# A change to a kernel

A Trainium2 kernel in Tile for eight cores. Each change is traced through the code before it is run; then its result is given, and at the end why.

## The inputs

From the reference program:

~~~python
D_MODEL = 1024
BATCH = 1
SEQ = 512
DEPTH = 2
CHUNK = 64
N_META = 16
N_HEADS_A = 8
HEAD_DIM = 64
D_A = N_HEADS_A * HEAD_DIM
N_IDX_HEADS = 8
IDX_DIM = HEAD_DIM
TOPK_MAX = 256
POOL_WINDOWS = (2, 4, 8, 16)
N_POOL_GROUPS = len(POOL_WINDOWS)
D_B = D_MODEL // 2
POOL_GROUP_DIM = D_B // N_POOL_GROUPS
Q_BLOCK = 128
ROPE_THETA = 10000.0
EPS = 1e-6
NEG_INF = -1e30
IN_WIDTHS = (D_A, HEAD_DIM, HEAD_DIM, D_A, D_B, D_B, N_IDX_HEADS * IDX_DIM, IDX_DIM, N_IDX_HEADS, 2 * D_MODEL)
D_IN = sum(IN_WIDTHS)
kernel_name = 'hybrid_dsa_pool_gated_block'
_drawn_inputs = setup_float32
def setup_float32(seed: int = 0) -> dict:
    key = jax.random.key(0)
    ks = jax.random.split(key, 12)
    def nrm(k, shape, scale):
        return scale * jax.random.normal(k, shape, jnp.float32)
    return {
        'x': nrm(ks[0], (BATCH, SEQ, D_MODEL), 1.0),
        'meta_tokens': nrm(ks[1], (N_META, D_MODEL), 1.0),
        'norm_gain': 1.0 + nrm(ks[2], (DEPTH, D_MODEL), 0.05),
        'w_in': nrm(ks[3], (DEPTH, D_MODEL, D_IN), D_MODEL ** -0.5),
        'q_norm_gain': 1.0 + nrm(ks[4], (DEPTH, HEAD_DIM), 0.05),
        'k_norm_gain': 1.0 + nrm(ks[5], (DEPTH, HEAD_DIM), 0.05),
        'pool_w': nrm(ks[6], (DEPTH, N_POOL_GROUPS, POOL_GROUP_DIM, POOL_GROUP_DIM), POOL_GROUP_DIM ** -0.5),
        'pool_b': nrm(ks[7], (DEPTH, D_B), 0.02),
        'pool_scale': 1.0 + nrm(ks[8], (DEPTH, D_B), 0.1),
        'w_branch_a': nrm(ks[9], (DEPTH, D_A, D_MODEL), D_A ** -0.5),
        'w_branch_b': nrm(ks[10], (DEPTH, D_B, D_MODEL), D_B ** -0.5),
        'w_out': nrm(ks[11], (DEPTH, D_MODEL, D_MODEL), D_MODEL ** -0.5),
    }
def setup_float32(seed=0):
    import zlib
    import numpy as np
    out = dict(_drawn_inputs(seed))
    spreads = {}
    factors = {'q_norm_gain': 8.0, 'k_norm_gain': 8.0, 'pool_b': 6.016}
    for name, (base, spread) in spreads.items():
        noise = np.random.default_rng([zlib.crc32(name.encode()), seed]).standard_normal(out[name].shape)
        drawn = base * np.exp(spread * noise) if base else spread * noise
        out[name] = jnp.asarray(drawn.astype(out[name].dtype))
    for name, factor in factors.items():
        out[name] = (out[name] * factor).astype(out[name].dtype)
    return out
def setup_inputs():
    return {k: jnp.asarray(v).astype(jnp.bfloat16) for k, v in setup_float32(0).items()}
~~~

## The kernel

This version passes the check below. Parts that the changes do not touch are left out, as marked.

~~~python
import ml_dtypes
import numpy as np
from concourse import mybir
import concourse.bass as bass
from concourse.dve_ops import TENSOR_TENSOR_REDUCE_ADD_MAX
BF = mybir.dt.bfloat16
F16 = mybir.dt.float16
F32 = mybir.dt.float32
F32R = mybir.dt.float32r
A = mybir.AluOpType
AF = mybir.ActivationFunctionType
GROUPS = [list(range(8))]
NT = 80
EPS = 1e-6
def input_shard_spec():
    return {"x": (None, ("core_a", "core_b", "hbm"), None)}
def _core_tables():
    inv = (1.0 / (np.float32(10000.0) ** (np.arange(0, 64, 2, dtype=np.float32) / np.float32(64)))).astype(np.float32)
    tab = np.zeros((8, 128, 160 + 264), np.float32)
    for c in range(8):
        pos = np.concatenate([16 + 64 * c + np.arange(64), np.arange(16)]).astype(np.float32)
        ang = (pos[:, None] * inv[None, :]).astype(np.float32)
# ... lines 23 to 31 left out
def _common_tables():
    ident = np.eye(128, dtype=np.float32)
    q = np.arange(128) % 64
    pair = (q[:, None] == q[None, :]).astype(np.float32)
    rot = np.zeros((128, 128), np.float32)
    for b in (0, 64):
        for d in range(32):
            rot[b + d + 32, b + d] = -1.0
            rot[b + d, b + d + 32] = 1.0
    rotd = np.zeros((128, 128), np.float32)
    rotd[0:64, 0:64] = rotd[0:64, 64:128] = rot[0:64, 0:64]
    sel_a, sel_b = pair.copy(), pair.copy()
    sel_a[64:], sel_b[:64] = 0.0, 0.0
    return np.concatenate([ident, sel_a, sel_b, rot, rotd], 1).astype(ml_dtypes.bfloat16)
def _pool_table():
    inv = np.zeros((4, 16), np.float32)
    for g, w in enumerate((2, 4, 8, 16)):
        inv[g] = 1.0 / np.minimum(np.arange(1, 17), w)
    return np.broadcast_to(inv.reshape(1, 64), (128, 64)).astype(np.float32)
def kernel(tc, ins, outs):
    nc = tc.nc
# ... lines 53 to 58 left out
    with (
        tc.sbuf_pool(name="const", bufs=1) as cst,
        tc.sbuf_pool(name="wts", bufs=1) as wp2,
        tc.sbuf_pool(name="wts1", bufs=1) as wp1,
        tc.sbuf_pool(name="work", bufs=1) as wk,
        tc.sbuf_pool(name="work2", bufs=2) as wk2,
        tc.psum_pool(name="pj", bufs=8) as ppj,
    ):
        w_in = ins["w_in"]
        xr = cst.tile([NT, 1024], BF, name="xr")
        nc.sync.dma_start(out=xr[0:64, :], in_=ins["x"][0])
        nc.sync.dma_start(out=xr[64:80, :], in_=ins["meta_tokens"][:, :])
        def wsrc(l, a, b):
            return w_in[l].rearrange("(k p) n -> p k n", p=128)[:, :, a:b]
        W = [dict(), dict()]
        def load_w(l, key, gate=None):
            d = W[l]
            def hold(t):
                if gate is not None:
                    nc.gpsimd.tensor_copy(t[0:1, 0, 0:1], gate[0:1, 1, 0:1])
            if key == "I":
                t = wp2.tile([128, 8, 584], BF, name="WI")
                hold(t)
                for hf in range(2):
                    nc.sync.dma_start(out=t[:, 4 * hf : 4 * hf + 4, :], in_=wsrc(l, 2176, 2760)[:, 4 * hf : 4 * hf + 4, :])
            elif key == "Q":
                t = wp2.tile([128, 8, 640], BF, name="WQ")
                hold(t)
                nc.sync.dma_start(out=t[:], in_=wsrc(l, 0, 640))
            elif key == "G":
                t = wp2.tile([128, 8, 512], BF, name="WG")
                hold(t)
                nc.sync.dma_start(out=t[:], in_=wsrc(l, 640, 1152))
            elif key == "U":
                t = wp2.tile([128, 8, 1024], BF, name="WU")
                hold(t)
                nc.sync.dma_start(out=t[:, :, 0:512], in_=wsrc(l, 1152, 1664))
                nc.sync.dma_start(out=t[:, :, 512:1024], in_=wsrc(l, 1664, 2176))
            elif key == "M":
                t = wp1.tile([128, 8, 2048], BF, name="WM")
                hold(t)
                for hf in (1, 0):
                    nc.sync.dma_start(out=t[:, :, 1024 * hf : 1024 * hf + 1024], in_=wsrc(l, 2760 + 1024 * hf, 3784 + 1024 * hf))
            elif key == "A":
                t = wp1.tile([128, 4, 1024], BF, name="WA")
                hold(t)
                nc.sync.dma_start(out=t[:], in_=ins["w_branch_a"][l].rearrange("(k p) n -> p k n", p=128))
            elif key == "B":
                t = wp1.tile([128, 4, 1024], BF, name="WB")
                hold(t)
                nc.sync.dma_start(out=t[:], in_=ins["w_branch_b"][l].rearrange("(k p) n -> p k n", p=128))
            elif key == "O":
                t = wp1.tile([128, 8, 1024], BF, name="WO")
                hold(t)
                nc.sync.dma_start(out=t[:], in_=ins["w_out"][l].rearrange("(k p) n -> p k n", p=128))
            d[key] = t
        sv0 = cst.tile([16, 128], BF, name="sv0")
        nc.sync.dma_start(out=sv0[:], in_=ins["norm_gain"].rearrange("l (k p) -> (l k) p", p=128))
        gb = cst.tile([128, 640], BF, name="gb")
        nc.scalar.dma_start(out=gb[:], in_=gtab[:, :])
        load_w(0, "I")
        sv = cst.tile([24, 128], BF, name="sv")
        nc.scalar.dma_start(out=sv[0:8, :], in_=ins["pool_b"].rearrange("l (k p) -> (l k) p", p=128))
        nc.scalar.dma_start(out=sv[8:16, :], in_=ins["pool_scale"].rearrange("l (k p) -> (l k) p", p=128))
        for i, nm in enumerate(("q_norm_gain", "k_norm_gain")):
            g = ins[nm]
            r = 16 + 4 * i
            for dup_ in range(2):
                o = 64 * dup_
                nc.scalar.dma_start(out=sv[r : r + 2, o : o + 64], in_=g[:, :])
                nc.scalar.dma_start(out=sv[r + 2 : r + 4, o : o + 32], in_=g[:, 32:64])
                nc.scalar.dma_start(out=sv[r + 2 : r + 4, o + 32 : o + 64], in_=g[:, 0:32])
        ct = cst.tile([128, 424], F32, name="ct")
        nc.sync.dma_start(out=ct[:], in_=ctab[bass.ds(pid_sp * 128, 128), :])
        load_w(0, "Q")
        pw = cst.tile([128, 8, 128], BF, name="pw")
        invt = cst.tile([128, 64], F32, name="invt")
        gf = cst.tile([128, 640], F32, name="gf")
        nc.vector.tensor_copy(gf[:], gb[:])
        idb, sel = gb[:, 0:128], (gb[:, 128:256], gb[:, 256:384])
        ident = gf[:, 0:128]
        rot = gf[:, 384:512]
        rotd = gf[0:64, 512:640]
        dup = gf[0:64, 128:256]
        invc = invt[:].rearrange("p (g t) -> p g t", g=4)
        cosT, sinT, vmask = ct[:, 0:80], ct[:, 80:160], ct[:, 160:424]
        id16 = cst.tile([128, 128], F16, name="id16")
        nc.vector.tensor_copy(id16[:], idb)
        onesr = cst.tile([128, 128], F32R, name="onesr")
        nc.vector.memset(onesr[:].bitcast(F32), 1.0 / 1024.0)
        blkr = cst.tile([128, 128], F32R, name="blkr")
# ... lines 150 to 152 left out
        ones1 = cst.tile([128, 1], F32, name="ones1")
        nc.vector.memset(ones1[:], 1.0)
        epsc = cst.tile([128, 1], F32, name="epsc")
        nc.vector.memset(epsc[:], EPS)
        QI = cst.tile([128, 8, 128], F32, name="QI")
        nc.gpsimd.memset(QI[:], 0.0)
        QB = cst.tile([128, 4, 160], F32, name="QB")
        nc.gpsimd.memset(QB[:], 0.0)
        U = cst.tile([128, 4, 112], F32, name="U")
        nc.gpsimd.memset(U[:], 0.0)
        ps = ppj.tile([128, 8, NT], BF, name="pj", tag="pj")
        for k in range(8):
            nc.tensor.transpose(ps[:, k, :], xr[:, k * 128 : (k + 1) * 128], idb[0:NT, 0:NT])
        xT = wk2.tile([128, 8, NT], F32, name="xT")
        nc.vector.tensor_copy(xT[:], ps[:])
        vec = cst.tile([128, 40], F32, name="vec")
        for o, n, t in ((0, 16, sv0), (16, 24, sv)):
            ps = ppj.tile([128, n], BF, name="pj", tag="pj")
            nc.tensor.transpose(ps[:], t[:], idb[0:n, 0:n])
            nc.vector.tensor_copy(vec[:, o : o + n], ps[:])
        for l in range(2):
            last = l == 1
            Wl = W[l]
            gain = vec[:, 8 * l : 8 * l + 8]
            def bc(ap, n):
                return ap.unsqueeze(1).broadcast_to([ap.shape[0], n, ap.shape[1]])
            sq = wk.tile([128, 8, NT], F32R, name="sq", tag="LS")
            nc.scalar.activation(out=sq[:], in_=xT[:], func=AF.Square)
            xg = wk.tile([128, 8, NT], F32, name="xg", tag="t25b")
            nc.vector.tensor_tensor(out=xg[:], in0=xT[:], in1=gain.unsqueeze(2).broadcast_to([128, 8, NT]), op=A.mult)
            ps = ppj.tile([128, NT], F32, name="pj", tag="pj")
            for k in range(8):
                nc.tensor.matmul(ps[:], lhsT=onesr[:], rhs=sq[:, k, :], start=k == 0, stop=k == 7)
            rstd = wk.tile([128, NT], F32, name="rstd")
            nc.scalar.activation(out=rstd[:], in_=ps[:], func=AF.Ln, bias=epsc[:])
            nc.scalar.activation(out=rstd[:], in_=rstd[:], func=AF.Exp, scale=-0.5)
            h32 = wk.tile([128, 8, NT], F32, name="h32", tag="t25a")
            hi = wk.tile([128, 8, NT], F16, name="hi")
            lo = wk.tile([128, 8, NT], F16, name="lo")
            for hf in range(2):
# ... lines 193 to 195 left out
                nc.vector.tensor_tensor(out=lo[:, s, :], in0=h32[:, s, :], in1=hi[:, s, :], op=A.subtract)
            def proj(out, lhs, n=NT, parts=(0, 1)):
                srcs = [(hi, lo)[i] for i in parts]
                tot = 8 * len(srcs)
                i = 0
                for src in srcs:
                    for k in range(8):
                        nc.tensor.matmul(out, lhsT=lhs(k), rhs=src[:, k, 0:n], start=i == 0, stop=i == tot - 1)
                        i += 1
            def cols(Wt, a, n):
                return lambda k: Wt[:, k, a : a + n]
            WI = Wl["I"]
            def kproj(Wt, a, name):
                ps0 = ppj.tile([64, NT], F32, name="pj", tag="pj")
                proj(ps0[:], cols(Wt, a, 64))
                raw = wk.tile([64, NT], F32, name="raw" + name)
                nc.scalar.copy(out=raw[:], in_=ps0[:])
                ps = ppj.tile([128, 2, NT], F32, name="pj", tag="pj")
                nc.tensor.matmul(ps[:, 0, :], lhsT=dup, rhs=raw[:], start=True, stop=True)
                nc.tensor.matmul(ps[:, 1, :], lhsT=rotd, rhs=raw[:], start=True, stop=True)
                return ps
            ps = kproj(WI, 512, "i")
            kr = wk.tile([128, 2, NT], F32, name="kr")
            nc.vector.tensor_tensor(out=kr[:, 0, :], in0=ps[:, 0, :], in1=cosT, op=A.mult)
            nc.vector.tensor_tensor(out=kr[:, 1, :], in0=ps[:, 1, :], in1=sinT, op=A.mult)
            kir = wk.tile([128, 40], F32, name="kir")
# ... lines 222 to 225 left out
            KI = wk.tile([128, 8, 32], F32, name="KI")
            with tc.collective(replica_groups=GROUPS, shared_outs=[KI[:]], sems=1) as cc:
                (recv,) = cc.sems
                cc.remote_dma_broadcast_einops(KI[:], kir[:, 0:32], remote_sem=recv, repeat="R p f -> S p R f")
                cc.wait_inc(recv, 16, acquire=[KI[:]])
            if l == 0:
                load_w(0, "U", gate=KI)
            ps = ppj.tile([128, 2, 4, 64], F32, name="pj", tag="pj")
            qir = wk.tile([128, 4, 64], F32, name="qir")
            for p in range(4):
                proj(ps[:, 0, p, :], cols(WI, 128 * p, 128), n=64)
            nc.scalar.copy(out=qir[:], in_=ps[:, 0])
            nc.tensor.matmul(ps[:, 1].rearrange("p a b -> p (a b)"), lhsT=rot, rhs=qir[:].rearrange("p a b -> p (a b)"), start=True, stop=True)
            qt = wk.tile([128, 2, 4, 64], F32, name="qt", tag="q1")
            nc.vector.tensor_tensor(out=qt[:, 0], in0=qir[:], in1=bc(cosT[:, 0:64], 4), op=A.mult)
            nc.vector.tensor_tensor(out=qt[:, 1], in0=ps[:, 1], in1=bc(sinT[:, 0:64], 4), op=A.mult)
            for hf in range(2):
# ... lines 243 to 246 left out
            ps0 = ppj.tile([64, 8], F32, name="pj", tag="pj")
# ... lines 248 to 250 left out
            wrow = wk.tile([64, 8], F32, name="wrow")
            nc.scalar.copy(out=wrow[:], in_=ps0[:])
            ps = ppj.tile([128, 8], F32, name="pj", tag="pj")
            nc.tensor.matmul(ps[:], lhsT=dup, rhs=wrow[:], start=True, stop=True)
            wcol = wk.tile([128, 8], F32, name="wcol")
            nc.scalar.copy(out=wcol[:], in_=ps[:])
            WQ, WU = Wl["Q"], Wl["U"]
            send = wk.tile([128, 128], F32, name="send")
            send16 = send[:].bitcast(F16)
            k2 = wk.tile([128, 4, NT], F32, name="k2")
            ps = kproj(WQ, 512, "k")
            ksq = wk.tile([128, NT], F32R, name="ksq")
            nc.scalar.activation(out=ksq[:], in_=ps[:, 0, :], func=AF.Square)
            ps2 = ppj.tile([128, NT], F32, name="pj", tag="pj")
            nc.tensor.matmul(ps2[:], lhsT=blkr[:], rhs=ksq[:], start=True, stop=True)
            krs = wk.tile([128, NT], F32, name="krs")
            cs = wk.tile([128, 4, NT], F32, name="cs")
# ... lines 268 to 278 left out
            ps = ppj.tile([64, NT], F32, name="pj", tag="pj")
            proj(ps[:], cols(WQ, 576, 64), parts=rest)
            vT = wk.tile([64, 16], F16, name="vT")
# ... lines 282 to 284 left out
            RV = wk.tile([128, 9, 128], F32, name="RV")
            RV16 = RV[:].bitcast(F16)
            ps = ppj.tile([128, 4, NT], F32, name="pj", tag="pj")
# ... lines 288 to 292 left out
            mu = wk.tile([128, 4, 16], F16, name="mu")
            with tc.collective(replica_groups=GROUPS, shared_outs=[RV[:, 1:9, :]], sems=1) as cc:
                (recv,) = cc.sems
                cc.remote_dma_broadcast_einops(RV[:, 1:9, :], send[:], remote_sem=recv, repeat="R p f -> S p R f")
                cc.wait_inc(recv, 16, acquire=[RV[:, 1:9, :]])
            nc.scalar.copy(out=RV16[:, 0, 192:256].rearrange("p (g t) -> p g t", g=4), in_=ps[:, :, 64:80])
            nc.gpsimd.tensor_copy(U[:, :, 32:48], RV16[:, bass.ds(pid_g, 1), 192:256].rearrange("p o (g t) -> p (o g) t", g=4))
            if l == 0:
                nc.sync.dma_start(out=pw[:], in_=ins["pool_w"].rearrange("l g c d -> c (l g) d"))
                nc.sync.dma_start(out=invt[:], in_=itab[:, :])
                load_w(0, "G", gate=RV)
                load_w(0, "B")
                load_w(0, "M")
                load_w(0, "A")
                load_w(0, "O")
                load_w(1, "I")
                load_w(1, "Q")
                load_w(1, "U")
                load_w(1, "G")
            psq = ppj.tile([128, 4, NT], F32, name="pj", tag="pj")
            for p in range(4):
                proj(psq[:, p, :], lambda k, p=p: WQ[:, k, 128 * p : 128 * p + 128])
            qsq = wk.tile([128, 4, NT], F32R, name="qsq")
            nc.scalar.activation(out=qsq[:], in_=psq[:], func=AF.Square)
            q1 = wk.tile([128, 3, 4, NT], F32, name="q1")
            nc.vector.tensor_tensor(out=q1[:, 0], in0=psq[:], in1=bc(cs[:, 0, :], 4), op=A.mult)
            qraw = wk.tile([128, 4, NT], F32, name="qraw")
            nc.scalar.copy(out=qraw[:], in_=psq[:])
            psr = ppj.tile([128, 4, NT], F32, name="pj", tag="pj")
            nc.tensor.matmul(psr[:].rearrange("p a b -> p (a b)"), lhsT=rot, rhs=qraw[:].rearrange("p a b -> p (a b)"), start=True, stop=True)
            nc.vector.tensor_tensor(out=q1[:, 1], in0=psr[:], in1=bc(cs[:, 1, :], 4), op=A.mult)
            ps2 = ppj.tile([128, 4, NT], F32, name="pj", tag="pj")
            nc.tensor.matmul(ps2[:].rearrange("p a b -> p (a b)"), lhsT=blkr[:], rhs=qsq[:].rearrange("p a b -> p (a b)"), start=True, stop=True)
            qrs = wk.tile([128, 4, NT], F32, name="qrs")
# ... lines 327 to 334 left out
            psv = ppj.tile([128, 5, 64], F16, name="pj", tag="pj")
            V = wk.tile([128, 5, 64], F16, name="V")
            vs = wk.tile([64, 8, 64], F16, name="vs")
# ... lines 338 to 343 left out
            LS = wk.tile([128, 4, 528], F32, name="LS")
            lpm = ppj.tile([128, 4, 16], F32, name="pj", tag="pj")
            for p in range(4):
                lp = ppj.tile([128, 512], F32, name="pj", tag="pj")
# ... lines 348 to 351 left out
            nc.scalar.copy(out=LS[:, :, 512:528], in_=lpm[:])
            def sigmoid(out, src):
                nc.scalar.activation(out=out, in_=src, func=AF.Exp, scale=-1.0)
                nc.scalar.activation(out=out, in_=out, func=AF.Ln, bias=1.0)
                nc.scalar.activation(out=out, in_=out, func=AF.Exp, scale=-1.0)
            nt = 64 if last else NT
            def gate(key, off):
                ps = ppj.tile([128, 4, NT], F32, name="pj", tag="pj")
                for p in range(4):
                    proj(ps[:, p, 0:nt], lambda k: Wl[key][:, k, off + 128 * p : off + 128 * p + 128], n=nt, parts=rest)
                th = wk.tile([128, 4, NT], F32, name="th", tag="th")
                sigmoid(th[:, :, 0:nt], ps[:, :, 0:nt])
                sg = wk.tile([128, 4, NT], F32, name="sg" + key)
                nc.vector.tensor_tensor(out=sg[:, :, 0:nt], in0=ps[:, :, 0:nt], in1=th[:, :, 0:nt], op=A.mult)
                return sg
            sgb = gate("U", 512)
            sga = gate("G", 0)
            with tc.high_priority():
                spm = ppj.tile([128, 8, 8], F32, name="pj", tag="pj")
                for h in range(8):
                    nc.tensor.matmul(spm[:, h, :], lhsT=QI[:, h, :], rhs=kir[:, 32:40], start=True, stop=True)
                S = wk2.tile([128, 264], F32, name="S")
                prev = vmask
                for p in range(4):
                    sp = ppj.tile([128, 2, 256], F32, name="pj", tag="pj")
                    for j in range(2):
                        nc.tensor.matmul(sp[:, j, :], lhsT=QI[:, 2 * p + j, :], rhs=KI[:].rearrange("p r f -> p (r f)"), start=True, stop=True)
                    R = wk2.tile([128, 2, 264], F32, name="R", tag="Lm")
                    nc.scalar.activation(out=R[:, :, 256:264], in_=spm[:, 2 * p : 2 * p + 2, :], func=AF.Relu)
                    if p < 3:
                        nc.scalar.activation(out=R[:, :, 0:256], in_=sp[:], func=AF.Relu)
                    else:
                        for j in range(2):
                            nc.scalar.activation(out=R[:, j, 0:256], in_=sp[:, j, :], func=AF.Relu)
                    for j in range(2):
                        h = 2 * p + j
                        S = wk2.tile([128, 264], F32, name="S")
                        nc.vector.scalar_tensor_tensor(out=S[:], in0=R[:, j, :], scalar=wcol[:, h : h + 1], in1=prev, op0=A.mult, op1=A.add)
                        prev = S[:]
                NR = 11
                LN = 8 * NR
                LO = 128 - LN
                sw = wk.tile([128, 264], F32, name="sw")
                m8 = wk.tile([128, LN], F32, name="m8")
# ... lines 396 to 402 left out
                m8x = wk.tile([128, LN], F32, name="m8x")
                nc.vector.tensor_copy(m8x[0:64, :], m8[64:128, :])
                nc.vector.tensor_copy(m8x[64:128, :], m8[0:64, :])
                mm = wk.tile([128, LN - LO + 1], F32, name="mm")
                thr = wk.tile([128, 4], F32, name="thr")
                nc.vector.tensor_tensor(out=mm[:], in0=m8[:, LO - 1 : LN], in1=m8x[:, LO - 1 : LN][:, ::-1], op=A.min)
                nc.vector.reduce_max(out=thr[:, 0:1], in_=mm[:], axis=mybir.AxisListType.X)
                nc.vector.tensor_tensor(out=thr[:, 1:2], in0=m8[:, LN - 1 : LN], in1=thr[:, 0:1], op=A.is_gt)
                pf = ppj.tile([1, 1], F32, name="pj", tag="pj")
                nc.tensor.matmul(pf[:], lhsT=thr[:, 1:2], rhs=ones1[:], start=True, stop=True)
                fl = wk.tile([1, 1], mybir.dt.int32, name="fl")
                nc.vector.tensor_copy(fl[:], pf[:])
            nfl = nc.vector.value_load(fl[0:1, 0:1])
            with tc.If(nfl > 0):
                g8 = wk.tile([128, 128], F32, name="g8")
                g8x = wk.tile([128, 128], F32, name="g8x")
# ... lines 419 to 431 left out
            m2 = wk.tile([128, 264], BF, name="m2")
            nc.vector.tensor_scalar(out=m2[:], in0=S[:], scalar1=thr[:, 2:3], scalar2=-1e30, op0=A.is_lt, op1=A.mult)
            a1 = wk.tile([128, 4, 112], F32, name="a1")
            a2 = wk.tile([128, 3, 112], F32, name="a2")
            a3 = wk.tile([128, 2, 112], F32, name="a3")
            a4 = wk.tile([128, 1, 112], F32, name="a4")
# ... lines 438 to 442 left out
            pm = wk.tile([128, 4, NT], F32, name="pm")
# ... lines 444 to 446 left out
            pooled = wk.tile([128, 4, NT], F16, name="pooled")
            gp.tensor_tensor(out=pooled[:, :, 0:64], in0=pm[:, :, 0:64], in1=U[:, :, 48:112], op=A.subtract)
            gp.tensor_tensor(out=pooled[:, :, 64:80], in0=pm[:, :, 64:80], in1=U[:, :, 16:32], op=A.subtract)
            ps = ppj.tile([128, 4, NT], F32, name="pj", tag="pj")
            for g in range(4):
                nc.tensor.matmul(ps[:, g, :], lhsT=pw[:, 4 * l + g, :], rhs=pooled[:, g, :], start=True, stop=True)
            mx = wk.tile([128, 4, NT], F32, name="mx")
            for g in range(4):
                nc.vector.tensor_scalar(out=mx[:, g, :], in0=ps[:, g, :], scalar1=vec[:, 16 + 4 * l + g : 17 + 4 * l + g], scalar2=vec[:, 24 + 4 * l + g : 25 + 4 * l + g], op0=A.add, op1=A.mult)
            zb = wk.tile([128, 4, NT], F16, name="zb")
            gp.tensor_tensor(out=zb[:, :, 0:nt], in0=mx[:, :, 0:nt], in1=sgb[:, :, 0:nt], op=A.mult)
            tg = wk.tile([128, 16, NT], F32, name="tg")
            def merge(fs):
                for f0 in fs:
                    ps = ppj.tile([128, 4, NT], F32, name="pj", tag="pj")
                    for j in range(4):
                        proj(ps[:, j, 0:nt], lambda k: Wl["M"][:, k, 128 * (f0 + j) : 128 * (f0 + j) + 128], n=nt, parts=rest)
                    sigmoid(tg[:, f0 : f0 + 4, 0:nt], ps[:, :, 0:nt])
            merge((8, 12, 0, 4))
            zb2 = wk.tile([128, 8, NT], F32, name="zb2", tag="t25b")
            for hf in range(2):
                ps = ppj.tile([128, 4, NT], F32, name="pj", tag="pj")
                for j in range(4):
                    f = 4 * hf + j
                    for k in range(4):
                        nc.tensor.matmul(ps[:, j, 0:nt], lhsT=Wl["B"][:, k, 128 * f : 128 * f + 128], rhs=zb[:, k, 0:nt], start=k == 0, stop=k == 3)
                nc.vector.tensor_tensor(out=zb2[:, 4 * hf : 4 * hf + 4, 0:nt], in0=ps[:, :, 0:nt], in1=tg[:, 8 + 4 * hf : 12 + 4 * hf, 0:nt], op=A.mult)
            if last:
                xrow = wk.tile([64, 1024], F32, name="xrow", tag="q1")
                for hf in range(2):
                    ps = ppj.tile([64, 4, 128], F32, name="pj", tag="pj")
                    for j in range(4):
                        nc.tensor.transpose(ps[:, j, :], xT[:, 4 * hf + j, 0:64], ident)
                    nc.scalar.copy(out=xrow[:, 512 * hf : 512 * hf + 512], in_=ps[:].rearrange("p a b -> p (a b)"))
            MF = ppj.tile([128, 512], F32, name="pj", tag="pj")
            mfm = ppj.tile([128, 16], F32, name="pj", tag="pj")
            for hf in range(2):
                nc.tensor.matmul(MF[:].rearrange("p (r h f) -> p r h f", r=8, h=2)[:, :, hf, :], lhsT=sel[hf], rhs=m2[:, 0:256].rearrange("p (r f) -> p r f", r=8), start=True, stop=True)
                nc.tensor.matmul(mfm[:, 8 * hf : 8 * hf + 8], lhsT=sel[hf], rhs=m2[:, 256:264], start=True, stop=True)
            madd = wk.tile([128, 528], F32, name="madd")
            nc.scalar.copy(out=madd[:, 0:512], in_=MF[:])
            nc.vector.tensor_copy(madd[:, 512:528], mfm[:])
            po = ppj.tile([128, 4, NT], F32, name="pj", tag="pj")
            mq = None
            if not last:
                pm_ = ppj.tile([128, 16], F32, name="pj", tag="pj")
                for p in range(4):
                    qw = QB[:, p, 128:160]
                    nc.tensor.matmul(pm_[32 * p : 32 * p + 32, :], lhsT=qw, rhs=k2[:, 3, 64:80], start=True, stop=True, tile_position=(0, 32 * p))
                st = wk.tile([128, 4], F32, name="mst")
                nc.vector.reduce_max(out=st[:, 0:1], in_=pm_[:], axis=mybir.AxisListType.X)
                nc.vector.tensor_scalar(out=st[:, 1:2], in0=st[:, 0:1], scalar1=-0.125, scalar2=None, op0=A.mult)
                Pm = wk.tile([128, 16], F16, name="Pm")
                nc.scalar.activation(out=Pm[:], in_=pm_[:], func=AF.Exp, scale=0.125, bias=st[:, 1:2], accum_out=st[:, 2:3])
                nc.vector.reciprocal(out=st[:, 3:4], in_=st[:, 2:3])
                dm = wk.tile([128, 128], F16, name="dm")
                nc.vector.tensor_scalar(out=dm[:], in0=id16[:], scalar1=st[:, 3:4], scalar2=None, op0=A.mult)
                pst = ppj.tile([16, 128], F32, name="pj", tag="pj")
                nc.tensor.matmul(pst[:], lhsT=Pm[:], rhs=dm[:], start=True, stop=True)
                PmT = wk.tile([16, 4, 2, 16], F16, name="PmT")
                nc.scalar.copy(out=PmT[:].rearrange("p a b c -> p (a b c)"), in_=pst[:])
                for h in range(2):
                    nc.tensor.matmul(po[64 * h : 64 * h + 64, :, 64:80], lhsT=V[0:16, 4, :], rhs=PmT[:, :, h, :], start=True, stop=True, skip_group_check=True)
            for p in range(4):
                st = wk2.tile([128, 4], F32, name="st")
                Lm = wk2.tile([128, 528], F32, name="Lm")
                nc.vector.custom_op(TENSOR_TENSOR_REDUCE_ADD_MAX, out=Lm[:], in0=LS[:, p, :], in1=madd[:], s0=-3e38, s1=1.0, accum_out=st[:, 0:1])
                nc.vector.tensor_scalar(out=st[:, 1:2], in0=st[:, 0:1], scalar1=-0.125, scalar2=None, op0=A.mult)
                P = wk2.tile([128, 528], F16, name="P")
                nc.scalar.activation(out=P[:], in_=Lm[:], func=AF.Exp, scale=0.125, bias=st[:, 1:2], accum_out=st[:, 2:3])
                nc.vector.reciprocal(out=st[:, 3:4], in_=st[:, 2:3])
                dg = wk2.tile([128, 128], F16, name="dg")
                nc.vector.tensor_scalar(out=dg[:], in0=id16[:], scalar1=st[:, 3:4], scalar2=None, op0=A.mult)
                pt = ppj.tile([128, 4, 128], F32, name="pj", tag="pj")
                ptm = ppj.tile([16, 128], F32, name="pj", tag="pj")
                for t in range(4):
                    nc.tensor.matmul(pt[:, t, :], lhsT=P[:, 128 * t : 128 * t + 128], rhs=dg[:], start=True, stop=True, skip_group_check=True)
                nc.tensor.matmul(ptm[:], lhsT=P[:, 512:528], rhs=dg[:], start=True, stop=True)
                PT = wk2.tile([128, 5, 2, 64], F16, name="PT")
                nc.vector.tensor_copy(PT[:, 0:4].rearrange("p a b c -> p a (b c)"), pt[:])
                nc.scalar.copy(out=PT[0:16, 4].rearrange("p b c -> p (b c)"), in_=ptm[:])
                for h in range(2):
                    o = po[64 * h : 64 * h + 64, p, 0:64]
                    for t in range(4):
                        nc.tensor.matmul(o, lhsT=V[:, t, :], rhs=PT[:, t, h, :], start=t == 0, stop=False, skip_group_check=True)
                    nc.tensor.matmul(o, lhsT=V[0:16, 4, :], rhs=PT[0:16, 4, h, :], start=False, stop=True, skip_group_check=True)
            za = wk.tile([128, 4, NT], F16, name="za")
            nc.vector.scalar_tensor_tensor(out=za[:, :, 0:nt], in0=sga[:, :, 0:nt], scalar=1.0, in1=po[:, :, 0:nt], op0=A.mult, op1=A.mult)
            z = wk.tile([128, 8, NT], F16, name="z")
            za2 = wk.tile([128, 8, NT], F32, name="za2", tag="t25a")
            for hf in range(2):
                ps = ppj.tile([128, 4, NT], F32, name="pj", tag="pj")
# ... lines 539 to 541 left out
                        nc.tensor.matmul(ps[:, j, 0:nt], lhsT=Wl["A"][:, k, 128 * f : 128 * f + 128], rhs=za[:, k, 0:nt], start=k == 0, stop=k == 3)
# ... lines 543 to 545 left out
            if not last:
                xn = wk2.tile([128, 8, NT], F32, name="xT")
                for hf in range(2):
                    ps = ppj.tile([128, 4, NT], F32, name="pj", tag="pj")
# ... lines 550 to 552 left out
                            nc.tensor.matmul(ps[:, j, :], lhsT=Wl["O"][:, k, 128 * f : 128 * f + 128], rhs=z[:, k, :], start=k == 0, stop=k == 7)
# ... lines 554 to 558 left out
            else:
                ofull = wp1.tile([64, 2, 8, 512], BF, name="ofull", tag="WM")
                ob = wk.tile([64, 2, 512], BF, name="ob")
                dst = outs[0][0].rearrange("(r p) f -> p r f", p=64)
                for hf in range(2):
                    ps = ppj.tile([64, 512], F32, name="pj", tag="pj")
                    for k in range(8):
                        nc.tensor.matmul(ps[:], lhsT=z[:, k, 0:64], rhs=Wl["O"][:, k, 512 * hf : 512 * hf + 512], start=k == 0, stop=k == 7)
# ... lines 567 to 573 left out
~~~

## The check

Each version is built for the chip and then run in the instruction-level simulator with its race detector on. The run must end, and the outputs must be finite and agree with the reference within bounds. A version can fail by a data race, a semaphore race, a deadlock, NaN or inf, wrong values, a read of memory that it has not written, or a refusal by the build. The simulator fills memory that was never written with NaN and refuses most reads of bytes that still belong to an earlier tile. Tile gives a tile its slot at its first write; tiles of one tag take their slots in the order in which the code first writes them, while other ready work may be reordered; a deadlock over slots is found when the kernel is built.

## Change 1, to the kernel above

~~~diff
--- before.py
+++ after.py
@@ -42,7 +42,9 @@
     rotd[0:64, 0:64] = rotd[0:64, 64:128] = rot[0:64, 0:64]
     sel_a, sel_b = pair.copy(), pair.copy()
     sel_a[64:], sel_b[:64] = 0.0, 0.0
-    return np.concatenate([ident, sel_a, sel_b, rot, rotd], 1).astype(ml_dtypes.bfloat16)
+    swd = np.zeros((128, 128), np.float32)
+    swd[0:64] = sel_a[0:64][np.arange(64) ^ 32]
+    return np.concatenate([ident, sel_a, sel_b, rot, rotd, swd], 1).astype(ml_dtypes.bfloat16)
 def _pool_table():
     inv = np.zeros((4, 16), np.float32)
     for g, w in enumerate((2, 4, 8, 16)):
@@ -62,7 +64,8 @@
         tc.sbuf_pool(name="wts1", bufs=1) as wp1,
         tc.sbuf_pool(name="work", bufs=1) as wk,
         tc.sbuf_pool(name="work2", bufs=2) as wk2,
-        tc.psum_pool(name="pj", bufs=8) as ppj,
+        tc.psum_pool(name="pj", bufs=5) as ppj,
+        tc.psum_pool(name="sc", bufs=3) as psc,
     ):
         w_in = ins["w_in"]
         xr = cst.tile([NT, 1024], BF, name="xr")
@@ -114,31 +117,27 @@
             d[key] = t
         sv0 = cst.tile([16, 128], BF, name="sv0")
         nc.sync.dma_start(out=sv0[:], in_=ins["norm_gain"].rearrange("l (k p) -> (l k) p", p=128))
-        gb = cst.tile([128, 640], BF, name="gb")
+        gb = cst.tile([128, 768], BF, name="gb")
         nc.scalar.dma_start(out=gb[:], in_=gtab[:, :])
         load_w(0, "I")
-        sv = cst.tile([24, 128], BF, name="sv")
+        sv = cst.tile([16, 128], BF, name="sv")
         nc.scalar.dma_start(out=sv[0:8, :], in_=ins["pool_b"].rearrange("l (k p) -> (l k) p", p=128))
         nc.scalar.dma_start(out=sv[8:16, :], in_=ins["pool_scale"].rearrange("l (k p) -> (l k) p", p=128))
-        for i, nm in enumerate(("q_norm_gain", "k_norm_gain")):
-            g = ins[nm]
-            r = 16 + 4 * i
-            for dup_ in range(2):
-                o = 64 * dup_
-                nc.scalar.dma_start(out=sv[r : r + 2, o : o + 64], in_=g[:, :])
-                nc.scalar.dma_start(out=sv[r + 2 : r + 4, o : o + 32], in_=g[:, 32:64])
-                nc.scalar.dma_start(out=sv[r + 2 : r + 4, o + 32 : o + 64], in_=g[:, 0:32])
+        sg4 = cst.tile([4, 64], BF, name="sg4")
+        nc.scalar.dma_start(out=sg4[0:2, :], in_=ins["q_norm_gain"][:, :])
+        nc.scalar.dma_start(out=sg4[2:4, :], in_=ins["k_norm_gain"][:, :])
         ct = cst.tile([128, 424], F32, name="ct")
         nc.sync.dma_start(out=ct[:], in_=ctab[bass.ds(pid_sp * 128, 128), :])
         load_w(0, "Q")
         pw = cst.tile([128, 8, 128], BF, name="pw")
         invt = cst.tile([128, 64], F32, name="invt")
-        gf = cst.tile([128, 640], F32, name="gf")
+        gf = cst.tile([128, 768], F32, name="gf")
         nc.vector.tensor_copy(gf[:], gb[:])
         idb, sel = gb[:, 0:128], (gb[:, 128:256], gb[:, 256:384])
         ident = gf[:, 0:128]
         rot = gf[:, 384:512]
         rotd = gf[0:64, 512:640]
+        swd = gf[0:64, 640:768]
         dup = gf[0:64, 128:256]
         invc = invt[:].rearrange("p (g t) -> p g t", g=4)
         cosT, sinT, vmask = ct[:, 0:80], ct[:, 80:160], ct[:, 160:424]
@@ -166,10 +165,21 @@
         xT = wk2.tile([128, 8, NT], F32, name="xT")
         nc.vector.tensor_copy(xT[:], ps[:])
         vec = cst.tile([128, 40], F32, name="vec")
-        for o, n, t in ((0, 16, sv0), (16, 24, sv)):
-            ps = ppj.tile([128, n], BF, name="pj", tag="pj")
-            nc.tensor.transpose(ps[:], t[:], idb[0:n, 0:n])
-            nc.vector.tensor_copy(vec[:, o : o + n], ps[:])
+        ps = ppj.tile([128, 16], BF, name="pj", tag="pj")
+        nc.tensor.transpose(ps[:], sv0[:], idb[0:16, 0:16])
+        nc.vector.tensor_copy(vec[:, 0:16], ps[:])
+        def small_vectors():
+            ps = ppj.tile([128, 16], BF, name="pj", tag="pj")
+            nc.tensor.transpose(ps[:], sv[:], idb[0:16, 0:16])
+            nc.vector.tensor_copy(vec[:, 16:32], ps[:])
+            ps = ppj.tile([64, 4], BF, name="pj", tag="pj")
+            nc.tensor.transpose(ps[:], sg4[:], idb[0:4, 0:4])
+            g4 = cst.tile([64, 4], F32, name="g4")
+            nc.vector.tensor_copy(g4[:], ps[:])
+            ps = ppj.tile([128, 2, 4], F32, name="pj", tag="pj")
+            nc.tensor.matmul(ps[:, 0, :], lhsT=dup, rhs=g4[:], start=True, stop=True)
+            nc.tensor.matmul(ps[:, 1, :], lhsT=swd, rhs=g4[:], start=True, stop=True)
+            nc.vector.tensor_copy(vec[:, 32:40].rearrange("p (i j l) -> p j i l", i=2, j=2), ps[:].rearrange("p j (i l) -> p j i l", i=2))
         for l in range(2):
             last = l == 1
             Wl = W[l]
@@ -229,6 +239,7 @@
                 cc.remote_dma_broadcast_einops(KI[:], kir[:, 0:32], remote_sem=recv, repeat="R p f -> S p R f")
                 cc.wait_inc(recv, 16, acquire=[KI[:]])
             if l == 0:
+                small_vectors()
                 load_w(0, "U", gate=KI)
             ps = ppj.tile([128, 2, 4, 64], F32, name="pj", tag="pj")
             qir = wk.tile([128, 4, 64], F32, name="qir")
@@ -301,11 +312,11 @@
                 nc.sync.dma_start(out=pw[:], in_=ins["pool_w"].rearrange("l g c d -> c (l g) d"))
                 nc.sync.dma_start(out=invt[:], in_=itab[:, :])
                 load_w(0, "G", gate=RV)
-                load_w(0, "B")
-                load_w(0, "M")
-                load_w(0, "A")
-                load_w(0, "O")
-                load_w(1, "I")
+                load_w(0, "B", gate=RV)
+                load_w(0, "M", gate=RV)
+                load_w(0, "A", gate=RV)
+                load_w(0, "O", gate=RV)
+                load_w(1, "I", gate=RV)
                 load_w(1, "Q")
                 load_w(1, "U")
                 load_w(1, "G")
@@ -366,14 +377,22 @@
                 return sg
             sgb = gate("U", 512)
             sga = gate("G", 0)
+            tg = wk.tile([128, 16, NT], F32, name="tg")
+            def merge(fs):
+                for f0 in fs:
+                    ps = ppj.tile([128, 4, NT], F32, name="pj", tag="pj")
+                    for j in range(4):
+                        proj(ps[:, j, 0:nt], lambda k: Wl["M"][:, k, 128 * (f0 + j) : 128 * (f0 + j) + 128], n=nt, parts=rest)
+                    sigmoid(tg[:, f0 : f0 + 4, 0:nt], ps[:, :, 0:nt])
+            merge((8, 12))
             with tc.high_priority():
-                spm = ppj.tile([128, 8, 8], F32, name="pj", tag="pj")
+                spm = psc.tile([128, 8, 8], F32, name="pj", tag="sc")
                 for h in range(8):
                     nc.tensor.matmul(spm[:, h, :], lhsT=QI[:, h, :], rhs=kir[:, 32:40], start=True, stop=True)
                 S = wk2.tile([128, 264], F32, name="S")
                 prev = vmask
                 for p in range(4):
-                    sp = ppj.tile([128, 2, 256], F32, name="pj", tag="pj")
+                    sp = psc.tile([128, 2, 256], F32, name="pj", tag="sc")
                     for j in range(2):
                         nc.tensor.matmul(sp[:, j, :], lhsT=QI[:, 2 * p + j, :], rhs=KI[:].rearrange("p r f -> p (r f)"), start=True, stop=True)
                     R = wk2.tile([128, 2, 264], F32, name="R", tag="Lm")
@@ -408,7 +427,7 @@
                 nc.vector.tensor_tensor(out=mm[:], in0=m8[:, LO - 1 : LN], in1=m8x[:, LO - 1 : LN][:, ::-1], op=A.min)
                 nc.vector.reduce_max(out=thr[:, 0:1], in_=mm[:], axis=mybir.AxisListType.X)
                 nc.vector.tensor_tensor(out=thr[:, 1:2], in0=m8[:, LN - 1 : LN], in1=thr[:, 0:1], op=A.is_gt)
-                pf = ppj.tile([1, 1], F32, name="pj", tag="pj")
+                pf = psc.tile([1, 1], F32, name="pj", tag="sc")
                 nc.tensor.matmul(pf[:], lhsT=thr[:, 1:2], rhs=ones1[:], start=True, stop=True)
                 fl = wk.tile([1, 1], mybir.dt.int32, name="fl")
                 nc.vector.tensor_copy(fl[:], pf[:])
@@ -455,14 +474,7 @@
                 nc.vector.tensor_scalar(out=mx[:, g, :], in0=ps[:, g, :], scalar1=vec[:, 16 + 4 * l + g : 17 + 4 * l + g], scalar2=vec[:, 24 + 4 * l + g : 25 + 4 * l + g], op0=A.add, op1=A.mult)
             zb = wk.tile([128, 4, NT], F16, name="zb")
             gp.tensor_tensor(out=zb[:, :, 0:nt], in0=mx[:, :, 0:nt], in1=sgb[:, :, 0:nt], op=A.mult)
-            tg = wk.tile([128, 16, NT], F32, name="tg")
-            def merge(fs):
-                for f0 in fs:
-                    ps = ppj.tile([128, 4, NT], F32, name="pj", tag="pj")
-                    for j in range(4):
-                        proj(ps[:, j, 0:nt], lambda k: Wl["M"][:, k, 128 * (f0 + j) : 128 * (f0 + j) + 128], n=nt, parts=rest)
-                    sigmoid(tg[:, f0 : f0 + 4, 0:nt], ps[:, :, 0:nt])
-            merge((8, 12, 0, 4))
+            merge((0, 4))
             zb2 = wk.tile([128, 8, NT], F32, name="zb2", tag="t25b")
             for hf in range(2):
                 ps = ppj.tile([128, 4, NT], F32, name="pj", tag="pj")
@@ -478,60 +490,61 @@
                     for j in range(4):
                         nc.tensor.transpose(ps[:, j, :], xT[:, 4 * hf + j, 0:64], ident)
                     nc.scalar.copy(out=xrow[:, 512 * hf : 512 * hf + 512], in_=ps[:].rearrange("p a b -> p (a b)"))
-            MF = ppj.tile([128, 512], F32, name="pj", tag="pj")
-            mfm = ppj.tile([128, 16], F32, name="pj", tag="pj")
-            for hf in range(2):
-                nc.tensor.matmul(MF[:].rearrange("p (r h f) -> p r h f", r=8, h=2)[:, :, hf, :], lhsT=sel[hf], rhs=m2[:, 0:256].rearrange("p (r f) -> p r f", r=8), start=True, stop=True)
-                nc.tensor.matmul(mfm[:, 8 * hf : 8 * hf + 8], lhsT=sel[hf], rhs=m2[:, 256:264], start=True, stop=True)
-            madd = wk.tile([128, 528], F32, name="madd")
-            nc.scalar.copy(out=madd[:, 0:512], in_=MF[:])
-            nc.vector.tensor_copy(madd[:, 512:528], mfm[:])
-            po = ppj.tile([128, 4, NT], F32, name="pj", tag="pj")
-            mq = None
-            if not last:
-                pm_ = ppj.tile([128, 16], F32, name="pj", tag="pj")
+            with tc.high_priority():
+                MF = psc.tile([128, 512], F32, name="pj", tag="sc")
+                mfm = psc.tile([128, 16], F32, name="pj", tag="sc")
+                for hf in range(2):
+                    nc.tensor.matmul(MF[:].rearrange("p (r h f) -> p r h f", r=8, h=2)[:, :, hf, :], lhsT=sel[hf], rhs=m2[:, 0:256].rearrange("p (r f) -> p r f", r=8), start=True, stop=True)
+                    nc.tensor.matmul(mfm[:, 8 * hf : 8 * hf + 8], lhsT=sel[hf], rhs=m2[:, 256:264], start=True, stop=True)
+                madd = wk.tile([128, 528], F32, name="madd")
+                nc.scalar.copy(out=madd[:, 0:512], in_=MF[:])
+                nc.vector.tensor_copy(madd[:, 512:528], mfm[:])
+                po = ppj.tile([128, 4, NT], F32, name="pj", tag="pj")
+                mq = None
+                if not last:
+                    pm_ = ppj.tile([128, 16], F32, name="pj", tag="pj")
+                    for p in range(4):
+                        qw = QB[:, p, 128:160]
+                        nc.tensor.matmul(pm_[32 * p : 32 * p + 32, :], lhsT=qw, rhs=k2[:, 3, 64:80], start=True, stop=True, tile_position=(0, 32 * p))
+                    st = wk.tile([128, 4], F32, name="mst")
+                    nc.vector.reduce_max(out=st[:, 0:1], in_=pm_[:], axis=mybir.AxisListType.X)
+                    nc.vector.tensor_scalar(out=st[:, 1:2], in0=st[:, 0:1], scalar1=-0.125, scalar2=None, op0=A.mult)
+                    Pm = wk.tile([128, 16], F16, name="Pm")
+                    nc.scalar.activation(out=Pm[:], in_=pm_[:], func=AF.Exp, scale=0.125, bias=st[:, 1:2], accum_out=st[:, 2:3])
+                    nc.vector.reciprocal(out=st[:, 3:4], in_=st[:, 2:3])
+                    dm = wk.tile([128, 128], F16, name="dm")
+                    nc.vector.tensor_scalar(out=dm[:], in0=id16[:], scalar1=st[:, 3:4], scalar2=None, op0=A.mult)
+                    pst = ppj.tile([16, 128], F32, name="pj", tag="pj")
+                    nc.tensor.matmul(pst[:], lhsT=Pm[:], rhs=dm[:], start=True, stop=True)
+                    PmT = wk.tile([16, 4, 2, 16], F16, name="PmT")
+                    nc.scalar.copy(out=PmT[:].rearrange("p a b c -> p (a b c)"), in_=pst[:])
+                    for h in range(2):
+                        nc.tensor.matmul(po[64 * h : 64 * h + 64, :, 64:80], lhsT=V[0:16, 4, :], rhs=PmT[:, :, h, :], start=True, stop=True, skip_group_check=True)
                 for p in range(4):
-                    qw = QB[:, p, 128:160]
-                    nc.tensor.matmul(pm_[32 * p : 32 * p + 32, :], lhsT=qw, rhs=k2[:, 3, 64:80], start=True, stop=True, tile_position=(0, 32 * p))
-                st = wk.tile([128, 4], F32, name="mst")
-                nc.vector.reduce_max(out=st[:, 0:1], in_=pm_[:], axis=mybir.AxisListType.X)
-                nc.vector.tensor_scalar(out=st[:, 1:2], in0=st[:, 0:1], scalar1=-0.125, scalar2=None, op0=A.mult)
-                Pm = wk.tile([128, 16], F16, name="Pm")
-                nc.scalar.activation(out=Pm[:], in_=pm_[:], func=AF.Exp, scale=0.125, bias=st[:, 1:2], accum_out=st[:, 2:3])
-                nc.vector.reciprocal(out=st[:, 3:4], in_=st[:, 2:3])
-                dm = wk.tile([128, 128], F16, name="dm")
-                nc.vector.tensor_scalar(out=dm[:], in0=id16[:], scalar1=st[:, 3:4], scalar2=None, op0=A.mult)
-                pst = ppj.tile([16, 128], F32, name="pj", tag="pj")
-                nc.tensor.matmul(pst[:], lhsT=Pm[:], rhs=dm[:], start=True, stop=True)
-                PmT = wk.tile([16, 4, 2, 16], F16, name="PmT")
-                nc.scalar.copy(out=PmT[:].rearrange("p a b c -> p (a b c)"), in_=pst[:])
-                for h in range(2):
-                    nc.tensor.matmul(po[64 * h : 64 * h + 64, :, 64:80], lhsT=V[0:16, 4, :], rhs=PmT[:, :, h, :], start=True, stop=True, skip_group_check=True)
-            for p in range(4):
-                st = wk2.tile([128, 4], F32, name="st")
-                Lm = wk2.tile([128, 528], F32, name="Lm")
-                nc.vector.custom_op(TENSOR_TENSOR_REDUCE_ADD_MAX, out=Lm[:], in0=LS[:, p, :], in1=madd[:], s0=-3e38, s1=1.0, accum_out=st[:, 0:1])
-                nc.vector.tensor_scalar(out=st[:, 1:2], in0=st[:, 0:1], scalar1=-0.125, scalar2=None, op0=A.mult)
-                P = wk2.tile([128, 528], F16, name="P")
-                nc.scalar.activation(out=P[:], in_=Lm[:], func=AF.Exp, scale=0.125, bias=st[:, 1:2], accum_out=st[:, 2:3])
-                nc.vector.reciprocal(out=st[:, 3:4], in_=st[:, 2:3])
-                dg = wk2.tile([128, 128], F16, name="dg")
-                nc.vector.tensor_scalar(out=dg[:], in0=id16[:], scalar1=st[:, 3:4], scalar2=None, op0=A.mult)
-                pt = ppj.tile([128, 4, 128], F32, name="pj", tag="pj")
-                ptm = ppj.tile([16, 128], F32, name="pj", tag="pj")
-                for t in range(4):
-                    nc.tensor.matmul(pt[:, t, :], lhsT=P[:, 128 * t : 128 * t + 128], rhs=dg[:], start=True, stop=True, skip_group_check=True)
-                nc.tensor.matmul(ptm[:], lhsT=P[:, 512:528], rhs=dg[:], start=True, stop=True)
-                PT = wk2.tile([128, 5, 2, 64], F16, name="PT")
-                nc.vector.tensor_copy(PT[:, 0:4].rearrange("p a b c -> p a (b c)"), pt[:])
-                nc.scalar.copy(out=PT[0:16, 4].rearrange("p b c -> p (b c)"), in_=ptm[:])
-                for h in range(2):
-                    o = po[64 * h : 64 * h + 64, p, 0:64]
+                    st = wk2.tile([128, 4], F32, name="st")
+                    Lm = wk2.tile([128, 528], F32, name="Lm")
+                    nc.vector.custom_op(TENSOR_TENSOR_REDUCE_ADD_MAX, out=Lm[:], in0=LS[:, p, :], in1=madd[:], s0=-3e38, s1=1.0, accum_out=st[:, 0:1])
+                    nc.vector.tensor_scalar(out=st[:, 1:2], in0=st[:, 0:1], scalar1=-0.125, scalar2=None, op0=A.mult)
+                    P = wk2.tile([128, 528], F16, name="P")
+                    nc.scalar.activation(out=P[:], in_=Lm[:], func=AF.Exp, scale=0.125, bias=st[:, 1:2], accum_out=st[:, 2:3])
+                    nc.vector.reciprocal(out=st[:, 3:4], in_=st[:, 2:3])
+                    dg = wk2.tile([128, 128], F16, name="dg")
+                    nc.vector.tensor_scalar(out=dg[:], in0=id16[:], scalar1=st[:, 3:4], scalar2=None, op0=A.mult)
+                    pt = psc.tile([128, 4, 128], F32, name="pj", tag="sc")
+                    ptm = psc.tile([16, 128], F32, name="pj", tag="sc")
                     for t in range(4):
-                        nc.tensor.matmul(o, lhsT=V[:, t, :], rhs=PT[:, t, h, :], start=t == 0, stop=False, skip_group_check=True)
-                    nc.tensor.matmul(o, lhsT=V[0:16, 4, :], rhs=PT[0:16, 4, h, :], start=False, stop=True, skip_group_check=True)
-            za = wk.tile([128, 4, NT], F16, name="za")
-            nc.vector.scalar_tensor_tensor(out=za[:, :, 0:nt], in0=sga[:, :, 0:nt], scalar=1.0, in1=po[:, :, 0:nt], op0=A.mult, op1=A.mult)
+                        nc.tensor.matmul(pt[:, t, :], lhsT=P[:, 128 * t : 128 * t + 128], rhs=dg[:], start=True, stop=True, skip_group_check=True)
+                    nc.tensor.matmul(ptm[:], lhsT=P[:, 512:528], rhs=dg[:], start=True, stop=True)
+                    PT = wk2.tile([128, 5, 2, 64], F16, name="PT")
+                    nc.vector.tensor_copy(PT[:, 0:4].rearrange("p a b c -> p a (b c)"), pt[:])
+                    nc.scalar.copy(out=PT[0:16, 4].rearrange("p b c -> p (b c)"), in_=ptm[:])
+                    for h in range(2):
+                        o = po[64 * h : 64 * h + 64, p, 0:64]
+                        for t in range(4):
+                            nc.tensor.matmul(o, lhsT=V[:, t, :], rhs=PT[:, t, h, :], start=t == 0, stop=False, skip_group_check=True)
+                        nc.tensor.matmul(o, lhsT=V[0:16, 4, :], rhs=PT[0:16, 4, h, :], start=False, stop=True, skip_group_check=True)
+                za = wk.tile([128, 4, NT], F16, name="za")
+                nc.vector.scalar_tensor_tensor(out=za[:, :, 0:nt], in0=sga[:, :, 0:nt], scalar=1.0, in1=po[:, :, 0:nt], op0=A.mult, op1=A.mult)
             z = wk.tile([128, 8, NT], F16, name="z")
             za2 = wk.tile([128, 8, NT], F32, name="za2", tag="t25a")
             for hf in range(2):
~~~

### Trace

1. Hunks in order.
 - `_common_tables` gains `swd`; the table grows from 640 to 768 columns.
 - PSUM: pool `pj` goes from 8 to 5 slots; a new pool `sc` has 3.
 - `gb` and `gf` widen to 768; `sv` has 16 rows; `sg4` [4,64] replaces the twelve gain DMAs.
 - The setup loop becomes a transpose of `sv0` plus `small_vectors()`, which fills `vec[:, 16:40]` and adds tile `g4`; it is called after the KI collective of layer 0.
 - `gate=RV` is added to the loads of B, M, A, O and layer 1's I.
 - `tg`, `merge` and `merge((8, 12))` move ahead of the score block; `merge((0, 4))` stays.
 - `spm`, `sp`, `pf`, `MF`, `mfm`, `pt`, `ptm` move to tag `sc`.
 - The block from `MF` to `za` goes under `tc.high_priority()`.

2. `swd`: is the swap right? `swd[k] = sel_a[k ^ 32]`, so the matmul output at m is g[(m % 64) ^ 32]. For m = 0 that is g[32], for m = 40 g[8], for m = 127 g[31]. The old DMAs put `g[:, 32:64]` in columns 0..31 and `g[:, 0:32]` in 32..63, twice. The values are equal. `swd = gf[0:64, 640:768]` is the sixth block. All are F32 operands starting at partition 0.

3. Layout of `vec[:, 32:40]`. The old rows of `sv` 16..23 were q l0, q l1, q-swapped l0, l1, then the same for k: column 32 + 4i + 2j + l. The new copy views the output as `(i j l)` and the source as j, (i l), where the `g4` columns are q0, q1, k0, k1. Column 35 receives i=0, j=1, l=1, the swapped q of layer 1. The mapping matches. `vec[:, 16:32]` still has pool bias at 16 and scale at 24. The first printed reads of columns 16..31 come late in the layer; the gains belong to the q/k normalisation after `kproj(WQ, 512, "k")`, traced after `small_vectors()`. The lines that consume the gains are left out; the printed index-key path uses only `cosT` and `sinT`.

4. PSUM forms in `small_vectors`: the bf16 transposes have 16 and 4 columns, even counts at unit step, the form in which the Trainium skill's PSUM page has each element land at its own address. The two fp32 matmuls use disjoint columns of one bank, each a complete group, so the second start clears bits and not data. VectorE has one PSUM input per instruction.

5. PSUM slots: 5 + 3 = 8 banks, and the widest tile, [128,512] F32, is 2048 bytes. Does `sc` starve? `spm` lives across `sp0..sp3`, leaving two slots: `sp2` waits for `sp0`, which the Relu copies release. Then `pf`, `MF`, `mfm`; then `pt0`, `ptm0`, `pt1`, with `ptm1` waiting on `pt0` or `ptm0`, each released by its copy to `PT`. No holder but `spm` needs a later `sc` tile, and the two slots left serve `sp0` and `sp1`.

6. Does `pj` with 5 starve? Peaks: `psq`, `psr`, `ps2` can hold three; `lpm` plus the `lp` tiles, two at least. In the high-priority block the first writes are `pm_`, `pst`, then `po` when not last. `po` lives until `za`, and the next `pj` tile (`za2`) needs `za` first. Earlier tiles (merge, `zb2`, `xrow`) are drained without any later `pj` tile. No cycle appears.

7. Gates. `hold` copies `gate[0:1, 1, 0:1]` of RV into one element of `t`; the DMA into `t` overwrites it, ordered as write after write. For layer 1's `WI`, the single slot is freed by the index projections, all traced before RV. Core 0's gather lands row 1, and `acquire=[RV[:, 1:9, :]]` orders that read.

8. `merge((8, 12))` moved: `nt`, `sigmoid`, `rest` and `Wl["M"]` are needed. Layer 0's M load is printed before it. Layer 1's M load is in left-out lines, so its place is not judged. `tg` slices 8..15 and 0..7 still all precede their readers.

9. SBUF space. Is there room for the widened tables? Usable space on trn2 is 224 KiB minus the 16 KiB descriptor scratch, by the SBUF page of the Trainium skill about 208 KiB, or 212992 bytes per partition. Everything is open at once, so the pools add up, each tile rounded to 32 bytes:
 - `wts` and `wts1`: 9344 + 10240 + 8192 + 16384 + 32768 + 8192 + 8192 + 16384 = 109696.
 - `work2`: xT 2560, S 1056, Lm/R 2112, st 32, P 1056, dg 256, PT 1280 = 8352; twice is 16704.
 - `const` before: xr 2048, sv0 256, gb 1280, sv 256, ct 1696, pw 2048, invt 256, gf 2560, id16 256, onesr and blkr 1024, ones1 and epsc 64, QI 4096, QB 2560, U 1792, vec 160 = 20352.
 - `work`, first part: LS 8448, t25a and t25b 5120, rstd 320, hi and lo 2560, both raws 640, kr 640, kir 160, KI 1024, qir 1024, q1/xrow 4096, wrow and wcol 64, send 512, k2 1280, ksq and krs 640, cs 1280, vT 32, RV 4608, mu 128, qsq, qraw, qrs 3840, V 640, vs 1024 = 38080.
 - `work`, second part: th and both sg 3840, sw 1056, m8 and m8x 704, mm 224, thr and fl 64, g8 and g8x 1024, m2 544, a1..a4 4480, pm 1280, pooled 640, mx 1280, zb 640, tg 5120, madd 2112, mst and Pm 64, dm and PmT 512, za 640, z 1280, ob 2048 = 27552. Pool `work` is 65632.
 - Before: 109696 + 16704 + 20352 + 65632 = 212384, which fits with 608 bytes over.

10. What the change adds: `gb` +256, `gf` +512, `sg4` +128, `g4` +32 = 928 bytes. `sv` loses partitions only, which saves no bytes per partition; moving `tg` or PSUM tiles saves none. The new total is 213312, 320 bytes above 212992. Without rounding, the small tiles give back 208 bytes: 213104, still 112 above. Any tile in left-out lines would only raise it. The one soft point is that the limit is stated as approximate.

11. Weighing: the gain layout, slot orders and gates all close. The space sum is the one fault, met when pools are placed, before any run, on every schedule. The forecast is a refusal by the build for lack of SBUF space; if the true limit is a few hundred bytes looser, the version should pass.

Verdict before the run: the build refuses it (chance of passing: 30 in 100).

### Result

The version was refused by the build.

~~~text
ValueError: Not enough space for pool "work2" with 16.3125 kb per partition, max_allocated=0 in MemoryType.SB. There was 15.84375 kb per partition left
Pool allocated at kernel.py:77
~~~

## Trying a fix

Steps 9 and 10 found it: `work2` needs 16.3125 kb (16704 bytes), but 15.84375 kb (16224) remains, 480 short. A repair must free 480 bytes. The `swd` block in `gf` costs 512; bf16 operands carry the gains exactly, so `gb` can serve both matmuls.

~~~diff
--- before.py
+++ after.py
@@ -132,11 +132,11 @@
         pw = cst.tile([128, 8, 128], BF, name="pw")
         invt = cst.tile([128, 64], F32, name="invt")
-        gf = cst.tile([128, 768], F32, name="gf")
-        nc.vector.tensor_copy(gf[:], gb[:])
+        gf = cst.tile([128, 640], F32, name="gf")
+        nc.vector.tensor_copy(gf[:], gb[:, 0:640])
         idb, sel = gb[:, 0:128], (gb[:, 128:256], gb[:, 256:384])
         ident = gf[:, 0:128]
         rot = gf[:, 384:512]
         rotd = gf[0:64, 512:640]
-        swd = gf[0:64, 640:768]
+        swd = gb[0:64, 640:768]
         dup = gf[0:64, 128:256]
         invc = invt[:].rearrange("p (g t) -> p g t", g=4)
@@ -175,8 +175,8 @@
             ps = ppj.tile([64, 4], BF, name="pj", tag="pj")
             nc.tensor.transpose(ps[:], sg4[:], idb[0:4, 0:4])
-            g4 = cst.tile([64, 4], F32, name="g4")
+            g4 = cst.tile([64, 4], BF, name="g4")
             nc.vector.tensor_copy(g4[:], ps[:])
             ps = ppj.tile([128, 2, 4], F32, name="pj", tag="pj")
-            nc.tensor.matmul(ps[:, 0, :], lhsT=dup, rhs=g4[:], start=True, stop=True)
+            nc.tensor.matmul(ps[:, 0, :], lhsT=gb[0:64, 128:256], rhs=g4[:], start=True, stop=True)
             nc.tensor.matmul(ps[:, 1, :], lhsT=swd, rhs=g4[:], start=True, stop=True)
             nc.vector.tensor_copy(vec[:, 32:40].rearrange("p (i j l) -> p j i l", i=2, j=2), ps[:].rearrange("p j (i l) -> p j i l", i=2))
~~~

Narrowing `gf` by 128 F32 columns frees 512 bytes, so 16736 remain against 16704, a margin of 32. Each gain is a bf16 input multiplied by one or zero, so both bf16 matmuls return it exactly. The other views of `gf` keep their columns. The risks are the thin margin and a fault that placement hid, chiefly a slot deadlock with `pj` at 5; neither shows in the printed lines. Chance of passing: 82 in 100.

The patched version passed the check.

The run confirms that 512 freed bytes suffice, that no further fault hides behind the placement and that the outputs agree; the patched version was not run on a chip. It cures the fault for the check and keeps the whole change, adding no order. It gives up only the float form of `swd` and `g4`. Another place to mend is `gf[:, 256:384]`, the float copy of `sel_b`, which no printed line reads.

## Why change 1 failed

The deciding rule comes from the message: a pool must fit into what is left of a partition. `work2` is opened last among the SBUF pools, so it reports what the others consumed. The code supplies the growth of 928 bytes, all in `const`. Before the change 928 − 480 = 448 bytes were spare, and that margin alone protected these lines.

On a chip. The build refuses this version, so no program exists and nothing reaches a chip.

The trace in hindsight. The forecast of the trace was right, and by the real cause; steps 9 and 10 decided it. The `work2` total agrees with the message; the growth of 928 bytes follows from the diff, since the message does not report it.

The margins counted from 212992 were off. Step 9's "fits with 608 bytes over" should be 448, and step 10's "320 bytes above" should be 480. The printed tile sums recount correctly, so 160 bytes per partition come from left-out lines or from the approximate limit; the message does not say which.

The result settles step 11's doubt only as to the outcome: whatever the exact limit is, it left no room for this version. The slot, gate and layout checks of steps 2 to 8 are supported by the patched version's pass, which keeps those lines except that the two matmuls on `g4` now take bf16 operands, the weights from `gb` and `g4` itself in bf16, where step 2 has F32 ones. Step 8 left layer 1's M load, in left-out lines, open.

To carry over. When a change widens constant tables in a kernel whose SBUF pools nearly fill a partition, add up bytes per partition over all pools, counting the float copy of each widened table and nothing saved by dropping rows.
